# A change to a kernel

A Trainium2 kernel in raw Bass. Each change is traced through the code before it is run; then its result is given, and at the end why.

## The inputs

From the reference program:

~~~python
D_MODEL = 1024
BATCH = 1
SEQ = 256
DEPTH = 2
GRID_W = 64
CTX_LEN = 256
HEAD_DIM = 64
MIX_HEADS = D_MODEL // HEAD_DIM
A_Q_HEADS = MIX_HEADS // 2
A_KV_HEADS = A_Q_HEADS // 4
B_Q_HEADS = MIX_HEADS - A_Q_HEADS
B_KV_HEADS = B_Q_HEADS // 4
WINDOW = 128
BLOCK = 128
NA_ROWS = 8
NA_COLS = 16
NA_QCOLS = 16
NA_KCOLS = NA_QCOLS + NA_COLS
C_HEADS = D_MODEL // (2 * HEAD_DIM)
C_V_DIM = 2 * HEAD_DIM
D_FF = 4 * D_MODEL
ROPE_THETA = 10000.0
EPS = 1e-6
A_QW = A_Q_HEADS * HEAD_DIM
A_KVW = A_KV_HEADS * HEAD_DIM
B_QW = B_Q_HEADS * HEAD_DIM
B_KVW = B_KV_HEADS * HEAD_DIM
EVEN_WIDTHS = (A_QW, A_KVW, A_KVW, B_QW, B_KVW, B_KVW)
EVEN_IN = A_QW + 2 * A_KVW + B_QW + 2 * B_KVW
EVEN_OUT = A_QW + B_QW
C_QKW = C_HEADS * 2 * HEAD_DIM
C_VW = C_HEADS * C_V_DIM
ODD_IN = 2 * C_QKW + C_VW
MLA_HEADS = D_MODEL // 2 // HEAD_DIM
MLA_NOPE = 64
MLA_ROPE = 32
MLA_QK = MLA_NOPE + MLA_ROPE
MLA_V = HEAD_DIM
Q_LORA = 3 * D_MODEL // 8
KV_LORA = D_MODEL // 4
Q_BLOCK = 128
def setup_inputs(seed=0):
    out = dict(first_inputs(seed))
    for name, value in second_inputs(seed + 1).items():
        if name != "x":
            out[name + "_2"] = value
    return out
def setup_inputs(seed=0):
    import zlib
    import numpy as np
    out = dict(_drawn_inputs(seed))
    spreads = {}
    factors = {'norm1_g': 3.989,
     'a_sink': 8.0,
     'b_rpb': 8.0,
     'lam_q1': 8.0,
     'subln_g': 3.911,
     'attn_norm_2': 4.921,
     'g_cq_2': 8.0,
     'g_ckv_2': 8.0,
     'g_mla_q_2': 8.0,
     'g_mla_k_2': 8.0,
     'g_dil_q_2': 8.0,
     'g_dil_k_2': 8.0,
     'ffn_norm_2': 2.846,
     'conv_b_2': 5.841}
    for name, (base, spread) in spreads.items():
        noise = np.random.default_rng([zlib.crc32(name.encode()), seed]).standard_normal(out[name].shape)
        drawn = base * np.exp(spread * noise) if base else spread * noise
        out[name] = jnp.asarray(drawn.astype(out[name].dtype))
    for name, factor in factors.items():
        out[name] = (out[name] * factor).astype(out[name].dtype)
    return out
~~~

## The kernel

This version passes the check below. Parts that the changes do not touch are left out, as marked.

~~~python
from contextlib import ExitStack
import math
import numpy as np
import concourse.bass as bass
from concourse import mybir
F32 = mybir.dt.float32
F32R = mybir.dt.float32r
I32 = mybir.dt.int32
ALU = mybir.AluOpType
ACT = mybir.ActivationFunctionType
AX_X = mybir.AxisListType.X
P = 128
D = 1024
KT = D // P
N = 256
TB = N // P
HD = 64
PW = 256
BANKS = 8
RAW = 6
SPLIT = 4
# ... lines 22 to 40 left out
ROWS = {}
# ... lines 42 to 47 left out
CONST = {}
# ... lines 49 to 54 left out
GROUPS = 4
GW = P // GROUPS
# ... lines 57 to 89 left out
        self.n, self.name, self.layer, self.k0, self.kts, self.c0, self.cols = n, name, layer, k0, kts, c0, cols
        self.kt_lo, self.col_lo = kt_lo, col_lo
        self.direct = direct
        self.users = []
        self.s = self.pool = self.low = None
class Unit:
    def __init__(self, kind, key, layer=0, panel=None, n=0, t=None, tb=0, i=0, g=0, c=0, up=0, ft=None, what=None,
                 job=None, map=0, wide=False, rope=False, src=None, dst=None, kts=0, width=0, name=None, gain=None,
                 shift=None, scale=None, gate=None, group=None, four=None, st=None):
        self.kind, self.key, self.layer, self.panel = kind, key, layer, panel
        self.n, self.t, self.tb, self.i, self.g, self.c, self.up, self.ft = n, t, tb, i, g, c, up, ft
        self.what, self.job, self.map, self.wide, self.rope = what, job, map, wide, rope
        self.src, self.dst, self.kts, self.width, self.name, self.gain = src, dst, kts, width, name, gain
        self.shift, self.scale, self.gate, self.group = shift, scale, gate, group
        self.st = st
        self.four = four
        self.u = None
        self.chunks, self.splits = [], []
def plan():
    units, panels, index = [], [], {}
    def add(kind, key=None, **fields):
# ... lines 111 to 115 left out
    def panel(name, layer, k0, kts, c0, cols=PW):
# ... lines 117 to 136 left out
    def norm(name, layer, width, gain, shift=None, scale=None, src="H", dst="AT", kts=KT):
        add("stat", ("stat", name, layer), name=name, layer=layer, width=width, gain=gain, shift=shift, scale=scale,
            src=src, dst=dst, kts=kts)
    def factored(name, layer, gain, width=N):
# ... lines 141 to 188 left out
    def mlp(layer, wide, later=(), first=None, after=None):
# ... lines 190 to 210 left out
    def project_out(name, layer, gate, wide, after=None):
# ... lines 212 to 233 left out
    for kind in "AB":
        for h in range(0, 8, 2):
            for b in range(TB):
                jobs += [job(kind=kind, layer=0, h=h + i, b=b, keys=512) for i in range(2)]
            for b in range(TB):
# ... lines 239 to 247 stand in the diff
    norm("n1", 1, 2 * N, "norm1_g", shift=0, scale=1)
    first = panel("odd_w_in", 0, 0, KT, 0)
    turns = ada_in_gap(10, 11)
    for i in range(4):
        for part in range(3):
# ... lines 253 to 270 left out
    st = factored("attn", 0, "attn_norm", 2 * N)
    mlp(1, False, after=st)
    for l in range(2):
# ... lines 274 to 331 left out
        after = factored("attn", 1, "attn_norm") if l == 0 else None
        ffn_up(0, range(4))
        for g, pairs in enumerate(groups):
            if g + 1 < len(groups):
                ffn_up(g + 1, range(1))
            for n in range(4):
# ... lines 338 to 340 left out
                if after is not None and g == len(groups) - 1 and n:
                    prepare(after, n - 1)
            if g + 1 < len(groups):
                ffn_up(g + 1, range(1, groups[g + 1]))
# ... lines 345 to 351 stand in the diff
        direct = name in ("ada_w", "w_uq_2", "w_ukv_2")
        if name in ("w_uq_2", "w_ukv_2"):
            parts = [(0, kts, 0, cols)]
        elif name in ("ada_w", "even_w_in", "odd_w_in") or (name == "w_in_2" and c0 >= 2 * PW):
            parts = [(k, kts // 2, 0, cols) for k in (0, kts // 2)]
        else:
            parts = [(0, kts, c, P) for c in (0, P)]
        for kt_lo, kn, col_lo, cn in parts:
# ... lines 360 to 362 left out
    for pos, x in enumerate(units):
        if x.kind not in ("post", "tail", "apply", "mix", "soft", "flush", "prep", "rstd", "final"):
            x.u = u
            u += 1
        if x.panel is not None:
            x.chunks = of_panel[x.panel]
            if x.wide:
                x.chunks = x.chunks[x.t:x.t + 1]
            for c in x.chunks:
                c.users.append(pos)
        if x.kind in ("ada_row", "ada"):
# ... lines 374 to 386 stand in the diff
        if x.kind == "relu2" or (x.kind == "conv" and x.up):
            x.hid = count["hid"]
            count["hid"] += 1
            if x.kind == "relu2":
# ... lines 391 to 408 left out
    at, lows = -1, [0, 0]
    for i, c in enumerate(split):
        c.s = i
        if i >= SPLIT:
            at = max(at, split[i - SPLIT].users[-1])
        before = [d for d in chunks[:max(0, c.n - RAW + 1)] if d.direct]
        loaded = before[-1].users[-1] if before else -1
        if loaded > at and before[-1].name != "ada_w":
            at = loaded
        elif loaded > at:
            at = min(loaded + 14, c.users[0] - 2)
        put_at = at
        while put_at + 2 < c.users[0] and units[put_at + 1].kind in ("stat", "apply", "prep"):
# ... lines 422 to 428 stand in the diff
            at = 0
        units[at].splits.append(c)
    return units, chunks, index
def two_block_kernel(nc, A, out_h):
    units, chunks, index = plan()
# ... lines 434 to 436 left out
    with ctx:
        def sb(name, shape, dt=F32):
            return ctx.enter_context(nc.sbuf_tensor(name, shape, dt))
        def sem(name):
            return ctx.enter_context(nc.semaphore(name))
        raw = sb("raw", [P, RAW, KT * P])
        parts = sb("parts", [P, SPLIT, 2, KT * P], F32R)
        H = sb("H", [P, KT, 2 * N])
        WORK = sb("WORK", [P, KT, 2 * N])
        with nc.sbuf_tensor("QT", [P, 16 * 512], F32) as QT:
            pass
        AT = sb("AT", [P, 2, KT, 2 * N], F32R)
# ... lines 449 to 452 left out
        PR = sb("PR", [P, 4, 512])
        with nc.sbuf_tensor("ROT", [P, 2, 512], F32) as ROT:
            pass
        PT = sb("PT", [P, 2, 512])
        LNV = sb("LNV", [P, 512])
        RSTD = sb("RSTD", [P, 2, 512])
        NWS = sb("NWS", [P, 16])
        TAB = sb("TAB", [P, 8, 384])
        CON = sb("CON", [P, CONST_W])
        PAR = sb("PAR", [P, PACK_W])
        ROW = sb("ROW", [P, ROWS_W])
        MOD = sb("MOD", [P, 2, 48, 2])
        GS = sb("GS", [P, 2, KT, 2])
        CS = sb("CS", [P, KT, GW])
        ADR = sb("ADR", [P, 2, PW])
# ... lines 468 to 476 left out
        DEN = sb("DEN", [P, 8])
# ... lines 478 to 483 left out
        RSS = sb("RSS", [P, 16])
# ... lines 485 to 498 stand in the diff
        NLAM = sb("NLAM", [P, 1])
        bank = ctx.enter_context(nc.psum_tensor("bank", [P, BANKS, 512], F32))
        HOT = TOK[0:32, 8192:8704]
        LOGS = TOK[0:8, 8704:9216]
        DROW = TOK[0:8, 9216:9728]
        FLIP = TOK[:, 0:8 * 384]
        RB = TOK[0:32, 9728:9736]
        RPAD = TOK[0:96, 9744:9744 + P]
        bank_filled = sem("bank_filled")
        bank_drained = [sem(f"bank_drained{b}") for b in range(BANKS)]
        chunk_in = [sem(f"chunk_in{s}") for s in range(RAW)]
        high_ready = sem("high_ready")
        low_ready = [sem("low_ready_vector"), sem("low_ready_pool")]
        norm_high = sem("norm_high")
# ... lines 513 to 516 left out
        root_turned = sem("root_turned")
        head_high = sem("head_high")
# ... lines 519 to 524 stand in the diff
        cs_cleared = sem("cs_cleared")
        silu_done = sem("silu_done")
# ... lines 527 to 535 left out
        sines_done = sem("sines_done")
        squares_ready = sem("squares_ready")
# ... lines 538 to 544 stand in the diff
        nm_ready = sem("nm_ready")
        comb_ready = sem("comb_ready")
# ... lines 547 to 562 left out
        def filled(eng, u):
            eng.wait_ge(bank_filled, u + 1)
        def consumed(eng, u):
            eng.wait_ge(bank_drained[u % BANKS], u // BANKS + 1)
# ... lines 567 to 570 left out
        ident = CON[:, 0:P]
# ... lines 572 to 581 left out
        KRF = PT[0:32, 1, 0:N]
# ... lines 583 to 634 left out
        def turned_part(x, part):
            return turned_o_to(x)[:, part]
        conv_hid = [index[("conv", x.layer, x.key[2], x.i, 1)].hid for x in units if x.kind == "conv"]
        diff_jobs = [x.job for x in units if x.kind == "value" and x.job["kind"] == "D"]
# ... lines 639 to 646 stand in the diff
            return QS[:, 8 * j["b"] + j["h"]:8 * j["b"] + j["h"] + 1]
        def out_place(j):
# ... lines 649 to 794 left out
        def resid_wait(pe, x, kt):
            if x.group is None:
                layer = {"even_w_out": 0, "odd_w_out": 1, "w_out_2": 2 + x.layer}[x.key[1]]
                if layer == 1:
                    consumed(pe, index[("turn_o", layer, kt // 2)].u)
                else:
                    pe.wait_ge(head_low, fours_done(layer, kt))
            elif x.group[0] == "relu2":
                y = index[x.group + (kt // 2, kt % 2 if x.wide else None)]
                pe.wait_ge(hid_ready, y.hid + 1)
            else:
                pe.wait_ge(hid_ready, index[x.group + (kt // 2, 1)].hid + 1)
# ... lines 807 to 838 left out
        def chunk_part(c, part):
            return parts[:, c.s % SPLIT, part, 0:c.kts * c.cols]
# ... lines 841 to 870 stand in the diff
                    landed(eng, c)
                    eng.wait_ge(high_ready, c.s + 1)
                    ng.tensor_tensor(chunk_part(c, 1), chunk_raw(c), chunk_part(c, 0).bitcast(F32), ALU.subtract)\
                        .then_inc(low_ready[pool], 1)
        def hidden(x, part):
# ... lines 876 to 878 left out
            lo = x.g % 2 * N
# ... lines 880 to 893 left out
        def h_tile_unit(pos, kt):
            for y in reversed(units[:pos]):
                if y.kind == "resid" and y.n == kt // 2 and (y.t is None or y.t == kt % 2):
                    return y
                if y.kind == "stat" and y.dst == "H":
                    return y
            return None
# ... lines 901 to 906 stand in the diff
                                                   if y.kind != "turn_o"):
                    run = before[-8:] if units[before[-1]].wide else before[-4:]
                    per = KT // len(run)
                    for i, q in enumerate(run[1:]):
# ... lines 911 to 917 left out
        def _(sp):
            sp.dma_start(PAR[:, :], A["pack"]).then_inc(pack_in, 16)
            for n, c in enumerate(chunks):
                if n == 2:
                    sp.dma_start(CON[:, :], A["const"]).then_inc(const_in, 16)
                if n == RAW:
                    sp.dma_start(H[:, :, 0:N], A["x_t"].rearrange("(k p) t -> p k t", p=P)).then_inc(small_in, 16)
                    sp.dma_start(H[:, :, N:2 * N], A["ctx_t"].rearrange("(k p) t -> p k t", p=P)).then_inc(small_in, 16)
                if n >= RAW:
# ... lines 927 to 929 left out
                    else:
                        sp.wait_ge(low_ready[old.pool], old.low + 1)
                sp.dma_start(chunk_raw(c).rearrange("p (k c) -> p k c", k=c.kts),
                             weight(c.name, c.layer, c.k0, c.kts, c.c0, c.cols)).then_inc(chunk_in[n % RAW], 16)
# ... lines 934 to 940 left out
        def _(pool):
            steps = [0]
            def step(ins):
                steps[0] += 1
                ins.then_inc(gstep, 1)
# ... lines 946 to 969 left out
            for i, (name, wid) in enumerate((("g_mla_q", QK), ("g_mla_k", QK), ("g_dil_q", HD), ("g_dil_k", HD))):
                for l in range(2):
                    at = ROWS[name] + l * wid
                    for half in range(1 if wid == QK else 2):
                        pool.dma_start(GC[HD * half:HD * half + HD, i, l:l + 1],
                                       A["rows"][at:at + HD].rearrange("(c o) -> c o", o=1)).then_inc(columns_in, 16)
            consumed(pool, index[("dil_row",)].u)
            pool.dma_start(dil_rows, DROW).then_inc(dil_out, 16)
            for pos, x in enumerate(units):
                if x.kind == "stat" and x.kts == KT:
                    for kt in range(1, x.summed):
# ... lines 981 to 983 left out
                        ins = nc.gpsimd.tensor_tensor(SQ[:, 0, 0:x.width], SQ[:, 0, 0:x.width], SQ[:, kt, 0:x.width],
                                                      ALU.add)
                        if kt < x.summed - 1:
# ... lines 987 to 995 stand in the diff
                    if x.layer == 0 and x.n == 2:
# ... lines 997 to 1016 left out
        def _(act):
            steps = [0]
            def step(ins):
                steps[0] += 1
                ins.then_inc(astep, 1)
            def settle():
                act.wait_ge(astep, steps[0])
            def copy(o, i):
                return nc.scalar.activation(o, i, ACT.Copy)
# ... lines 1026 to 1032 left out
            def hidden_high(x):
                act.wait_ge(sq_ready, x.hid + 1)
                copy(hidden(x, 0), hidden_exact(x)).then_inc(hid_high, 1)
            def high_parts(x):
                for c in x.splits:
# ... lines 1038 to 1040 left out
                    copy(chunk_part(c, 0), chunk_raw(c)).then_inc(high_ready, 1)
# ... lines 1042 to 1051 left out
            for pos, x in enumerate(units):
                k = x.kind
                b = bank[:, x.u % BANKS, :] if x.u is not None else None
                if k == "ada_row":
                    filled(act, x.u)
# ... lines 1057 to 1062 stand in the diff
                    nc.scalar.activation(LE[:, :], b[:, 0:2], ACT.Exp).then_inc(lam_exp, 1)
                elif k == "prep":
                    st = x.st
                    lo, hi = raw_cols(st)
# ... lines 1067 to 1070 left out
                    for kt in prep_tiles(x):
                        if st.width == 2 * N:
                            step(nc.scalar.activation(SQ[:, kt, N:2 * N], H[:, kt, 0:N], ACT.Square,
                                                      scale=par("final_g", kt)))
                            settle()
                        nc.scalar.activation(SQ[:, kt, 0:N], H[:, kt, 0:N], ACT.Square).then_inc(squares_ready, 1)
# ... lines 1077 to 1079 left out
                elif k == "rstd":
# ... lines 1081 to 1083 left out
                    if st.width == 2 * N:
# ... lines 1085 to 1093 left out
                        nc.scalar.activation(RSTD[:, st.n % 2, N:2 * N], RSTD[:, st.n % 2, N:2 * N], ACT.Exp,
                                             scale=-0.5).then_inc(final_rstd, 1)
# ... lines 1096 to 1101 left out
                elif k == "turn_r":
                    filled(act, x.u)
                    copy(RT[:, x.layer, :], b[:, 0:N].rearrange("p (t c) -> p t c", t=TB)[:, :, 0])\
                        .then_inc(bank_drained[x.u % BANKS], 1)
                elif k == "stat" and x.dst == "RAW":
                    pass
                elif k == "stat":
                    for kt in range(x.squared, x.kts):
                        square(pos, x, kt)
                    if not exp_set:
                        act.preload_act_table_set("natural_log_exp_and_others")
                        exp_set = True
# ... lines 1114 to 1119 left out
                    if x.n >= 2 and stats_by_n[x.n - 2].dst == "RAW":
                        consumed(act, last_scaled(stats_by_n[x.n - 2]).u)
                    elif x.n >= 2:
                        all_normed(act, stats_by_n[x.n - 2])
                    nc.scalar.activation(RSTD[:, x.n % 2, 0:x.width], LNV[:, 0:x.width], ACT.Exp, scale=-0.5)\
# ... lines 1125 to 1138 stand in the diff
                                    ins = nc.scalar.activation(AT[:, 0, kt, lo:hi], WORK[:, kt, lo:hi], ACT.Identity,
                                                               bias=MOD[:, x.layer, x.shift * KT + kt, v:v + 1])
                                ins.then_inc(norm_high, 1)
                elif k == "tok" and not x.rope:
# ... lines 1143 to 1160 left out
                    ins.then_inc(bank_drained[x.u % BANKS], 1)
# ... lines 1162 to 1190 left out
                elif k == "turn_p":
# ... lines 1192 to 1205 left out
                    copy(to, src).then_inc(bank_drained[x.u % BANKS], 1)
                elif k == "value" and x.four or k == "flush":
                    if k == "value":
                        filled(act, x.u)
                        copy(ROOTS[:, x.c % 2, :], b[:, N:2 * N]).then_inc(root_turned, 1)
                    if k == "flush" or x.job["j"] != first_four[x.job["layer"]]:
                        y = last_four[x.layer] if k == "flush" else fours[x.c - 1]
                        consumed(act, y.u)
                        copy(four_to(y, 0), OUT[:, y.c % 4, :]).then_inc(head_high, 1)
# ... lines 1215 to 1219 left out
                elif k == "relu2":
                    if x.relu == 0:
                        act.wait_ge(turn_ready, 1)
                        for half, sign in ((0, -1.0), (1, 1.0)):
                            step(nc.scalar.activation(MC[:, :, half, :], ANG[:, 1, :, :], ACT.Sin))
                            ins = nc.scalar.activation(MS[:, :, half, :], ANG[:, 0, :, :], ACT.Sin, scale=sign)
                            if half:
# ... lines 1227 to 1233 stand in the diff
                    nc.scalar.activation(PR[:, x.relu % 4, :], b, ACT.Relu).then_inc(bank_drained[x.u % BANKS], 1)
                    if late is not None:
# ... lines 1236 to 1245 left out
                elif k == "turn_k":
                    filled(act, x.u)
                    for tb in range(TB):
# ... lines 1249 to 1252 left out
                        else:
                            ins.then_inc(bank_drained[x.u % BANKS], 1)
                elif k == "mq":
                    filled(act, x.u)
                    copy(TOK[:, 0:1536].rearrange("p (t c) -> p t c", t=TB)[:, :, x.n * PW:(x.n + 1) * PW],
                         b.rearrange("p (t c) -> p t c", t=TB)).then_inc(bank_drained[x.u % BANKS], 1)
# ... lines 1259 to 1325 left out
        def _(dve):
            steps = [0]
            def step(ins):
                steps[0] += 1
                ins.then_inc(vstep, 1)
# ... lines 1331 to 1335 left out
            step(V.scalar_tensor_tensor(cs, cs, 1.0, par("c", 0, 16).rearrange("p (a b) -> p a b", b=2), ALU.add,
                                        ALU.mult))
# ... lines 1338 to 1343 stand in the diff
                               ("g_ckv", 2 * KVT, 16.0)):
# ... lines 1345 to 1437 left out
            for pos, x in enumerate(units):
                k = x.kind
                b = bank[:, x.u % BANKS, :] if x.u is not None else None
                drained = bank_drained[x.u % BANKS] if x.u is not None else None
                if k == "ada":
                    filled(dve, x.u)
                    bias = par("ada_b", 48 * x.layer + 2 * x.n, 2).rearrange("p (a b) -> p a b", b=1)
                    parts = b[:, 0:2 * P].rearrange("p (t g i) -> p t i g", t=2, g=GROUPS)[:, :, 0:2, :]
                    if x.c:
                        consumed(dve, ada_turns[x.c - 1].u)
                    step(V.tensor_reduce(ADS[:, :, :], parts, AX_X, ALU.add))
                    settle()
# ... lines 1450 to 1464 stand in the diff
                        .then_inc(drained, 1)
                elif k == "lam":
                    dve.wait_ge(lam_exp, 1)
                    V.scalar_tensor_tensor(NLAM[:, 0:1], LE[:, 1:2], -LAM_INIT, LE[:, 0:1], ALU.add, ALU.subtract)\
                        .then_inc(drained, 1)
                elif k == "prep":
                    st = x.st
                    lo, hi = raw_cols(st)
                    for kt in prep_tiles(x):
                        dve.wait_ge(raw_high, st.raw + kt + 1)
                        V.scalar_tensor_tensor(AT[:, 1, kt, lo:hi], H[:, kt, 0:N], raw_gain(st, kt),
                                               AT[:, 0, kt, lo:hi].bitcast(F32), ALU.mult, ALU.subtract)\
                            .then_inc(mod_ready, 1)
                elif k == "rstd":
                    st = x.st
                    p, sums = st.n % 2, bank[:, st.u % BANKS, :]
                    last = bank_drained[st.u % BANKS]
# ... lines 1482 to 1484 left out
                    if st.width == 2 * N:
# ... lines 1486 to 1489 left out
                        V.tensor_tensor(LNV[:, N:2 * N], sums[:, N:2 * N], LNV[:, 0:N], ALU.mult).then_inc(final_var, 1)
# ... lines 1491 to 1496 left out
                elif k == "latent":
                    filled(dve, x.u)
                    r = rstd_of(x.norm)
                    if x.n < 2:
                        V.tensor_tensor(CQ[:, 2 * x.n:2 * x.n + 2, :], b.rearrange("p (a t) -> p a t", a=2),
                                        over_tokens(r, 2), ALU.mult).then_inc(drained, 1)
                    else:
                        step(V.tensor_tensor(CQ[:, 4, :], b[:, 0:N], r, ALU.mult))
                        V.tensor_tensor(KRF, b[0:32, N:2 * N], r[0:32, :], ALU.mult).then_inc(drained, 1)
# ... lines 1506 to 1511 left out
                elif k == "stat":
                    parts = x.width // N
# ... lines 1514 to 1523 left out
                    newton(RSTD[:, x.n % 2, 0:x.width], b[:, 0:x.width], eps[:, e:e + 1], LNV[:, 0:x.width])\
# ... lines 1525 to 1531 stand in the diff
                                                         RSTD[:, x.n % 2, v * N:(v + 1) * N], ALU.mult, ALU.mult)
                            if x.dst == "AT":
# ... lines 1534 to 1541 stand in the diff
                    f = tok_even if x.layer == 0 else tok_odd
                    if x.rot >= 2:
# ... lines 1544 to 1565 left out
                    ins.then_inc(drained, 1)
# ... lines 1567 to 1708 left out
                elif k == "conv":
# ... lines 1710 to 1716 left out
                    for i in range(2):
# ... lines 1718 to 1722 left out
                        else:
                            ins.then_inc(drained, 1)
# ... lines 1725 to 1744 left out
        def _(pe):
            MM = nc.tensor.matmul
# ... lines 1747 to 1752 stand in the diff
                return ins
            def of_chunk(x, view, kt, c0, w):
                for c in x.chunks:
                    if c.kt_lo <= kt < c.kt_lo + c.kts and c.col_lo <= c0 < c.col_lo + c.cols:
                        at = (kt - c.kt_lo) * c.cols + c0 - c.col_lo
# ... lines 1758 to 1774 stand in the diff
                    else:
                        pe.wait_ge(squares_ready, x.square + kt + 1)
# ... lines 1777 to 1796 stand in the diff
                        last = MM(bank[GW * j:GW * j + GW, x.u % BANKS, 0:PW], CS[:, kt, :], exact(x, kt, 0, PW),
                                  start=kt < GROUPS, stop=kt >= KT - GROUPS, tile_position=(0, GW * j))
                elif k == "ada":
                    consumed(pe, ada_rows[x.c].u)
                    for t in range(2):
                        last = nc.tensor.transpose(b[:, t * P:(t + 1) * P], ADR[:, x.c % 2, t * P:(t + 1) * P], ident)
                elif k == "dil_row":
                    pe.wait_ge(tables_in, LOADS_SMALL)
                    last = MM(bank[0:8, x.u % BANKS, :], RB, HOT, start=True, stop=True)
                elif k == "flip":
# ... lines 1807 to 1810 left out
                    last = MM(b, CON[:, CONST["flip"]:CONST["flip"] + P], FLIP[:, x.i * 512:x.i * 512 + 512],
                              start=True, stop=True)
                elif k == "lam":
# ... lines 1814 to 1820 stand in the diff
                        last = split_product(b[:, tb * PW:(tb + 1) * PW], x, KT, 0, PW,
                                             lambda kt, part: AT[:, part, kt, t0:t0 + P], False,
                                             normed if k == "tok" else lambda kt: None)
                elif k == "turn_r":
                    consumed(pe, x.st.u)
                    r = rstd_of(x.st)
# ... lines 1827 to 1838 stand in the diff
                elif k == "turn_k":
                    consumed(pe, index[("latent", x.layer, 2)].u)
                    for tb in range(TB):
                        last = nc.tensor.transpose(b[:, 32 * tb:32 * tb + 32], KRF[:, tb * P:(tb + 1) * P],
                                                   ident[0:32, 0:32])
                elif k in ("mq", "mkv"):
# ... lines 1845 to 1847 left out
                    for tb in range(TB):
                        last = kloop(b[:, tb * PW:(tb + 1) * PW],
# ... lines 1850 to 1888 left out
                elif k == "value":
# ... lines 1890 to 1894 left out
                    for i, v in enumerate(vals):
                        last = MM(b[:, 0:v.shape[1]], PT[:, j["j"] % 2, i * P:(i + 1) * P], v,
                                  start=i == 0, stop=i == len(vals) - 1)
                elif k == "turn_o":
# ... lines 1899 to 1902 left out
                    for o, i in turn_o_pairs(x, b):
                        last = nc.tensor.transpose(o, i, ident)
                elif k in ("relu2", "conv", "resid"):
                    w = 2 * N if x.wide else N
# ... lines 1907 to 1916 stand in the diff
def _tiles(a):
# ... lines 1918 to 1928 left out
         _tiles(x["norm2_g"]), _tiles(x["final_g"][None]), _tiles(x["attn_norm_2"]), _tiles(x["ffn_norm_2"]),
# ... lines 1930 to 1949 left out
~~~

## The check

Each version is built for the chip and then run in the instruction-level simulator with its race detector on. The run must end, and the outputs must be finite and agree with the reference within bounds. A version can fail by a data race, a semaphore race, a deadlock, NaN or inf, wrong values, a read of memory that it has not written, or a refusal by the build. The simulator fills memory that was never written with NaN and refuses most reads of bytes that still belong to an earlier tile.

## Change 1, to the kernel above

~~~diff
--- before.py
+++ after.py
@@ -239,9 +239,9 @@
                 jobs += [job(kind="C" + kind, layer=0, h=h + i, b=b, keys=256) for i in range(2)]
     attention(jobs, list(ada(0, (2, 3, 4, 5))) + list(ada(1, (0, 1))))
     project_out("even_w_out", 0, 2, True)
+    norm("n2", 0, 2 * N, "norm2_g", shift=3, scale=4)
     for i in range(6):
         add("flip", ("flip", "dil", i), what="dil", i=i)
-    norm("n2", 0, 2 * N, "norm2_g", shift=3, scale=4)
     first = panel("mlp_w1", 0, 0, KT, 0)
     turns = ada_in_gap(8, 9)
     mlp(0, True, turns, first)
@@ -345,7 +345,7 @@
         st = after
     u = 0
     count = dict(mod=0, square=0, scaled=0, hid=0, rot=0, rope=0, post=0, conv=0, comb=0, sumsq=0, mid=0, rstd=0, nm=0,
-                 statn=0, mod_pool=0, sums=0, relu=0, ada_row=0, ada=0)
+                 statn=0, sums=0, relu=0, ada_row=0, ada=0)
     chunks, of_panel = [], []
     for name, layer, k0, kts, c0, cols in panels:
         mine = []
@@ -374,13 +374,12 @@
             x.c = count[x.kind]
             count[x.kind] += 1
         if x.kind == "stat":
-            x.mod, x.mod_pool = count["mod"], count["mod_pool"]
+            x.mod = count["mod"]
             x.no_sum = count["sums"]
             x.summed = 6 if x.width == 2 * N else 4
             x.square = count["square"]
             x.n = count["statn"]
-            count["mod"] += x.kts // 2 if x.dst == "AT" else x.kts
-            count["mod_pool"] += x.kts // 2 if x.dst == "AT" else 0
+            count["mod"] += x.kts
             count["sums"] += x.kts == KT
             count["square"] += x.kts
             count["statn"] += 1
@@ -422,7 +421,7 @@
             put_at += 1
         at = put_at
         assert at < c.users[0]
-        c.pool = int(c.name == "w_up_2" and c.col_lo == 0)
+        c.pool = 0
         c.low = lows[c.pool]
         lows[c.pool] += 1
         if at < 0:
@@ -485,14 +484,15 @@
         LSS = sb("LSS", [P, 16])
         POS = sb("POS", [P, TB], I32)
         POSF = sb("POSF", [P, TB])
-        ANG = sb("ANG", [P, 2, 2, 16])
-        KRD = sb("KRD", [P, 2, 2, 16])
+        ANG = PT[:, 0, 0:64].rearrange("p (i t c) -> p i t c", i=2, t=2)
+        KRD = PT[:, 0, 64:128].rearrange("p (i t c) -> p i t c", i=2, t=2)
         MC = sb("MC", [P, TB, 2, 16])
         MS = sb("MS", [P, TB, 2, 16])
         MCG = sb("MCG", [P, 2, 2, TB, 2, 16])
         MSG = sb("MSG", [P, 2, 2, TB, 2, 16])
         GC = sb("GC", [P, 4, 2])
         QS = sb("QS", [P, 16])
+        Z = sb("Z", [P, P], F32R)
         LV = sb("LV", [64, 4])
         LP = sb("LP", [64, 2])
         LE = sb("LE", [P, 2])
@@ -519,6 +519,7 @@
         head_low = sem("head_low")
         columns_in = sem("columns_in")
         sines_ready = sem("sines_ready")
+        zero_ready = sem("zero_ready")
         pack_in = sem("pack_in")
         const_in = sem("const_in")
         small_in = sem("small_in")
@@ -538,7 +539,6 @@
         rstd_ready = sem("rstd_ready")
         scaled = sem("scaled")
         mod_ready = sem("mod_ready")
-        mod_pool_ready = sem("mod_pool_ready")
         sum_ready = sem("sum_ready")
         hid_ready = sem("hid_ready")
         rope_done = sem("rope_done")
@@ -639,8 +639,10 @@
         total = 0
         for x in stats_by_n:
             if x.dst == "AT":
-                x.scaled = total
-                total += KT * (x.width // N)
+                x.scaled_at = []
+                for kt in range(KT):
+                    x.scaled_at.append(total)
+                    total += 1 if x.shift is not None and x.width == 2 * N and kt % 2 else x.width // N
         def scale_of(j):
             return HD ** -0.5
         def query_root(j):
@@ -841,30 +843,26 @@
         def landed(eng, c):
             eng.wait_ge(chunk_in[c.n % RAW], 16 * (c.n // RAW + 1))
         def tile_normed(eng, st, kt):
-            if st.dst != "AT":
-                eng.wait_ge(mod_ready, st.mod + kt + 1)
-            elif kt % 2:
-                eng.wait_ge(mod_pool_ready, st.mod_pool + kt // 2 + 1)
-            else:
-                eng.wait_ge(mod_ready, st.mod + kt // 2 + 1)
+            eng.wait_ge(mod_ready, st.mod + kt + 1)
         def all_normed(eng, st):
             tile_normed(eng, st, st.kts - 1)
-            if st.dst == "AT":
-                tile_normed(eng, st, st.kts - 2)
-        def norm_low(eng, ng, st, kt):
-            n = st.width // N
-            for v in range(n):
-                eng.wait_ge(scaled, st.scaled + kt * n + v + 1)
-                eng.wait_ge(norm_high, st.scaled + kt * n + v + 1)
-                lo, hi = v * N, v * N + N
+        def whole(st, kt):
+            return st.shift is not None and st.width == 2 * N and kt % 2
+        def norm_parts(st, kt):
+            n = 1 if whole(st, kt) else st.width // N
+            w = st.width // n
+            return [(v, st.scaled_at[kt] + v + 1, v * w, v * w + w) for v in range(n)]
+        def norm_low(st, kt):
+            for v, count, lo, hi in norm_parts(st, kt):
+                nc.vector.wait_ge(norm_high, count)
                 high = AT[:, 0, kt, lo:hi].bitcast(F32)
-                if st.shift is None or kt % 2:
-                    ins = ng.tensor_tensor(AT[:, 1, kt, lo:hi], WORK[:, kt, lo:hi], high, ALU.subtract)
+                if st.shift is None or whole(st, kt):
+                    ins = nc.vector.tensor_tensor(AT[:, 1, kt, lo:hi], WORK[:, kt, lo:hi], high, ALU.subtract)
                 else:
-                    ins = ng.scalar_tensor_tensor(AT[:, 1, kt, lo:hi], WORK[:, kt, lo:hi],
-                                                  MOD[:, st.layer, st.shift * KT + kt, v:v + 1], high,
-                                                  ALU.add, ALU.subtract)
-            ins.then_inc(mod_pool_ready if kt % 2 else mod_ready, 1)
+                    ins = nc.vector.scalar_tensor_tensor(AT[:, 1, kt, lo:hi], WORK[:, kt, lo:hi],
+                                                         MOD[:, st.layer, st.shift * KT + kt, v:v + 1], high,
+                                                         ALU.add, ALU.subtract)
+            ins.then_inc(mod_ready, 1)
         def low_parts(eng, ng, x, pool):
             for c in x.splits:
                 if c.pool == pool:
@@ -901,6 +899,9 @@
         early_squares = {}
         for pos, x in enumerate(units):
             if x.kind == "stat":
+                x.late_tiles = 0
+                if x.dst == "AT" and units[pos - 1].kind == "resid":
+                    x.late_tiles = 1 if x.width == 2 * N else 2
                 x.squared = (0 if x.src == "H" else x.kts) if x.dst != "RAW" else KT
                 before = [q for q in range(max(0, pos - 16), pos) if units[q].kind == "resid"]
                 if x.src == "H" and x.dst != "RAW" and before and all(y.kind in ("resid", "flip") for y in units[before[0]:pos]
@@ -987,9 +988,6 @@
                             step(ins)
                         else:
                             ins.then_inc(sum_ready, 1)
-                    if x.dst == "AT":
-                        for kt in range(1, KT, 2):
-                            norm_low(pool, nc.gpsimd, x, kt)
                 elif x.kind == "tok" and x.rope:
                     consumed(pool, x.u)
                     r = ROT[:, x.rot % 2, :].rearrange("p (t c) -> p t c", t=TB)
@@ -1057,6 +1055,10 @@
                     if x.c >= 2:
                         filled(act, ada_turns[x.c - 2].u)
                     copy(ADR[:, x.c % 2, :], bank[:, x.u % BANKS, 0:PW]).then_inc(bank_drained[x.u % BANKS], 1)
+                elif k == "flip" and x.what == "dil":
+                    filled(act, x.u)
+                    copy(TAB[:, :, :].rearrange("p h u -> p (h u)")[:, x.i * 512:x.i * 512 + 512], b)\
+                        .then_inc(bank_drained[x.u % BANKS], 1)
                 elif k == "lam":
                     act.wait_ge(setup_done, 1)
                     filled(act, x.u)
@@ -1125,14 +1127,16 @@
                         .then_inc(rstd_ready, 1)
                     if x.dst == "AT":
                         for kt in range(KT):
-                            for v in range(x.width // N):
-                                act.wait_ge(scaled, x.scaled + kt * (x.width // N) + v + 1)
-                                lo, hi = v * N, v * N + N
+                            for v, at, lo, hi in norm_parts(x, kt):
+                                act.wait_ge(scaled, at)
                                 if x.shift is None:
                                     ins = copy(AT[:, 0, kt, lo:hi], WORK[:, kt, lo:hi])
-                                elif kt % 2:
-                                    step(nc.scalar.activation(WORK[:, kt, lo:hi], WORK[:, kt, lo:hi], ACT.Identity,
-                                                              bias=MOD[:, x.layer, x.shift * KT + kt, v:v + 1]))
+                                elif whole(x, kt):
+                                    for w in range(2):
+                                        step(nc.scalar.activation(WORK[:, kt, w * N:w * N + N],
+                                                                  WORK[:, kt, w * N:w * N + N], ACT.Identity,
+                                                                  bias=MOD[:, x.layer, x.shift * KT + kt, w:w + 1],
+                                                                  scale=GS[:, x.n % 2, kt, w:w + 1]))
                                     settle()
                                     ins = copy(AT[:, 0, kt, lo:hi], WORK[:, kt, lo:hi])
                                 else:
@@ -1227,7 +1231,7 @@
                                 ins.then_inc(sines_ready, 1)
                             else:
                                 step(ins)
-                        exp_set = False
+                        act.preload_act_table_set("natural_log_exp_and_others")
                     filled(act, x.u)
                     if x.relu >= 4:
                         act.wait_ge(hid_ready, relus[x.relu - 4].hid + 1)
@@ -1338,6 +1342,7 @@
             settle()
             V.tensor_scalar(cs, cs, 0.5, None, ALU.mult).then_inc(silu_done, 1)
             dve.wait_ge(const_in, 16)
+            V.tensor_tensor(Z[:, :], ident, ident, ALU.subtract).then_inc(zero_ready, 1)
             dve.wait_ge(tables_in, LOADS_SMALL)
             for name, w, f in (("norm1_g", 16, 32.0), ("norm2_g", 16, 32.0), ("final_g", 8, 32.0),
                                ("attn_norm", 16, 32.0), ("ffn_norm", 16, 32.0), ("g_cq", 2 * QLT, math.sqrt(QLT * P)),
@@ -1450,15 +1455,13 @@
                     V.tensor_tensor(MOD[:, x.layer, 2 * x.n:2 * x.n + 2, :], ADS[:, :, :],
                                     bias.broadcast_to([P, 2, 2]), ALU.add).then_inc(drained, 1)
                 elif k == "flip":
-                    filled(dve, x.u)
                     tab = TAB[:, :, :].rearrange("p h u -> p (h u)")[:, x.i * 512:x.i * 512 + 512]
                     if x.what == "near":
+                        filled(dve, x.u)
                         near = CON[:, CONST["near"]:CONST["near"] + 64].rearrange("p (a c) -> p a c", a=1)
                         V.scalar_tensor_tensor(tab.rearrange("p (w c) -> p w c", c=64),
                                                b.rearrange("p (w c) -> p w c", c=64), 8.0,
                                                near.broadcast_to([P, 8, 64]), ALU.mult, ALU.add).then_inc(drained, 1)
-                    else:
-                        V.tensor_copy(tab, b).then_inc(drained, 1)
                 elif k == "dil_row":
                     filled(dve, x.u)
                     V.scalar_tensor_tensor(DROW, bank[0:8, x.u % BANKS, :], 8.0, LOGS, ALU.mult, ALU.add)\
@@ -1525,7 +1528,10 @@
                         .then_inc(drained, 1)
                     consumed(dve, x.u)
                     for kt in range(x.kts):
-                        for v in range(parts):
+                        if x.dst == "AT" and whole(x, kt):
+                            V.tensor_tensor(WORK[:, kt, :], H[:, kt, :], RSTD[:, x.n % 2, :], ALU.mult)\
+                                .then_inc(scaled, 1)
+                        for v in range(0 if x.dst == "AT" and whole(x, kt) else parts):
                             s = GS[:, x.n % 2, kt, v:v + 1] if x.scale is not None else gain_ap(x, kt)
                             ins = V.scalar_tensor_tensor(norm_dst(x, kt, v * N, (v + 1) * N),
                                                          norm_src(x, kt, x.width)[:, v * N:(v + 1) * N], s,
@@ -1534,8 +1540,10 @@
                                 ins.then_inc(scaled, 1)
                             elif v == parts - 1:
                                 ins.then_inc(mod_ready, 1)
-                        if x.dst == "AT" and kt % 2:
-                            norm_low(dve, V, x, kt - 1)
+                        if x.dst == "AT" and kt:
+                            norm_low(x, kt - 1)
+                    if x.dst == "AT":
+                        norm_low(x, KT - 1)
                 elif k == "tok" and x.rope:
                     filled(dve, x.u)
                     cols = PW if not (x.layer == 0 and x.n == 2) else P
@@ -1747,6 +1755,7 @@
             pe.wait_ge(memset_done, 8)
             pe.wait_ge(silu_done, 1)
             pe.wait_ge(const_in, 16)
+            pe.wait_ge(zero_ready, 1)
             def kloop(out, parts):
                 for i, (lhs, rhs) in enumerate(parts):
                     ins = MM(out, lhs, rhs, start=i == 0, stop=i == len(parts) - 1)
@@ -1758,17 +1767,17 @@
                         return view(c)[:, at:at + w]
             def exact(x, kt, c0, w):
                 return of_chunk(x, chunk_raw, kt, c0, w)
-            def split_product(out, x, kts, c0, w, other, weights_stay, ready):
-                for kt in range(kts):
+            def split_product(out, x, kts, c0, w, other, weights_stay, ready, at=None, opens=True, stops=True):
+                for kt in range(kts) if at is None else at:
                     ready(kt)
                     wh, wl = (of_chunk(x, lambda c, part=part: chunk_part(c, part), kt, c0, w) for part in range(2))
                     ah, al = other(kt, 0), other(kt, 1)
                     pairs = ((wh, ah), (wh, al), (wl, ah)) if weights_stay else ((ah, wh), (ah, wl), (al, wh))
                     for i, (stay, move) in enumerate(pairs):
-                        ins = MM(out, stay, move, start=kt == 0 and i == 0, stop=kt == kts - 1 and i == 2)
+                        ins = MM(out, stay, move, start=opens and kt == 0 and i == 0,
+                                 stop=kt == kts - 1 and i == 2 and stops)
                 return ins
-            def sums_of(x):
-                tiles = [0] + list(range(x.summed, KT)) if x.kts == KT else range(x.kts)
+            def sums_of(x, tiles):
                 for kt in tiles:
                     if x.kts == KT and kt == 0:
                         pe.wait_ge(sum_ready, x.no_sum + 1)
@@ -1777,20 +1786,85 @@
                     ins = MM(bank[:, x.u % BANKS, 0:x.width], ones[:, :], norm_squares(x, kt), start=kt == 0,
                               stop=kt == x.kts - 1)
                 return ins
+            def summed_tiles(x):
+                return [0] + list(range(x.summed, KT)) if x.kts == KT else list(range(x.kts))
+            def tiles_left(x):
+                return {0: summed_tiles(x), 1: [KT - 1], 2: [KT - 2, KT - 1]}[x.late_tiles]
+            def bank_free(x):
+                if x.u >= BANKS:
+                    consumed(pe, x.u - BANKS)
+            def weights_ready(x):
+                for c in x.chunks:
+                    if c.direct:
+                        landed(pe, c)
+                    else:
+                        pe.wait_ge(low_ready[c.pool], c.low + 1)
+            def column_product(x, c, kt, opens=True):
+                if x.kind == "tok":
+                    t0 = (x.tb + c) * P
+                    return split_product(bank[:, x.u % BANKS, c * PW:(c + 1) * PW], x, KT, 0, PW,
+                                         lambda kt, part: AT[:, part, kt, t0:t0 + P], False,
+                                         lambda kt: tile_normed(pe, x.norm, kt), [kt], opens, opens or c == 1)
+                w = 2 * N if x.wide else N
+                return split_product(bank[:, x.u % BANKS, c * N:c * N + w], x, KT, (x.t if x.wide else c) * P, P,
+                                     lambda kt, part: AT[:, part, kt, 0:w], True,
+                                     lambda kt: tile_normed(pe, x.norm, kt), [kt], opens, opens or c == 1)
+            def open_bank(x):
+                MM(bank[:, x.u % BANKS, :], Z[:, :], AT[:, 0, 0, :], start=True, stop=False)
+            def columns_of(x):
+                return range(1) if x.wide else range(2)
+            def side_by_side(x, y, z):
+                for i in range(KT + 2):
+                    for of, kt in ((x, i), (y, i), (z, i - 2)):
+                        if kt == 0:
+                            bank_free(of)
+                            weights_ready(of)
+                        if kt == 0 and of.kind == "tok":
+                            tile_normed(pe, of.norm, 0)
+                            open_bank(of)
+                        if 0 <= kt < KT:
+                            for c in columns_of(of):
+                                last = column_product(of, c, kt, of.kind != "tok")
+                            if kt == KT - 1:
+                                last.then_inc(bank_filled, 1)
+            def one_and_half(x, y):
+                for of in (x, y):
+                    bank_free(of)
+                    weights_ready(of)
+                tile_normed(pe, x.norm, 0)
+                open_bank(x)
+                for kt in range(KT):
+                    for c in range(2):
+                        last = column_product(x, c, kt, False)
+                    if kt == KT - 1:
+                        last.then_inc(bank_filled, 1)
+                    if kt % 2:
+                        column_product(y, 0, kt // 2)
+                for kt in range(KT // 2, KT):
+                    column_product(y, 0, kt)
+                for kt in range(KT):
+                    last = column_product(y, 1, kt)
+                last.then_inc(bank_filled, 1)
+            first_of = {}
+            for pos, x in enumerate(units):
+                if x.kind == "stat" and x.dst == "AT":
+                    n = 3 if x.width == 2 * N else 2
+                    users = [y for y in units[pos:pos + 24] if y.kind in ("tok", "relu2", "conv")][:n]
+                    first_of[users[0]] = users
+            together = {y for users in first_of.values() for y in users}
             for pos, x in enumerate(units):
                 if x.u is None or x.kind == "stat" and x.dst == "RAW":
                     continue
                 def normed(kt):
                     tile_normed(pe, x.norm, kt)
+                if x in together:
+                    if x in first_of:
+                        (side_by_side if len(first_of[x]) == 3 else one_and_half)(*first_of[x])
+                    continue
                 k = x.kind
                 b = bank[:, x.u % BANKS, :]
-                if x.u >= BANKS:
-                    consumed(pe, x.u - BANKS)
-                for c in x.chunks:
-                    if c.direct:
-                        landed(pe, c)
-                    else:
-                        pe.wait_ge(low_ready[c.pool], c.low + 1)
+                bank_free(x)
+                weights_ready(x)
                 if k == "ada_row":
                     for kt in range(KT):
                         j = kt % GROUPS
@@ -1814,7 +1888,7 @@
                     pe.wait_ge(setup_done, 1)
                     last = MM(b[:, 0:2], ones[0:64, :], LP[:, :], start=True, stop=True)
                 elif k == "stat":
-                    last = sums_of(x)
+                    last = sums_of(x, tiles_left(x))
                 elif k in ("tok", "dil"):
                     for tb in range(2):
                         t0 = ((x.tb if k == "tok" else 0) + tb) * P
@@ -1827,12 +1901,17 @@
                     for tb in range(TB):
                         last = nc.tensor.transpose(b[:, tb * P:(tb + 1) * P], r[:, tb * P:(tb + 1) * P], ident)
                 elif k == "latent":
-                    for i in range(2 if x.n < 2 else 1):
-                        if x.n == 0 and i == 1:
-                            consumed(pe, x.norm.u - BANKS)
-                            sums_of(x.norm).then_inc(bank_filled, 1)
-                        last = split_product(b[:, i * N:(i + 1) * N], x, KT, i * P, P,
-                                             lambda kt, part: AT[:, part, kt, 0:N], True, normed)
+                    if x.n == 0:
+                        normed(0)
+                        open_bank(x)
+                    for tiles in ([range(6), range(6, KT)] if x.n == 0 else [range(KT)]):
+                        if tiles[0]:
+                            bank_free(x.norm)
+                            sums_of(x.norm, summed_tiles(x.norm)).then_inc(bank_filled, 1)
+                        for i in range(2 if x.n < 2 else 1):
+                            last = split_product(b[:, i * N:(i + 1) * N], x, KT, i * P, P,
+                                                 lambda kt, part: AT[:, part, kt, 0:N], True, normed, tiles,
+                                                 x.n > 0, x.n > 0 or i == 1)
                     if x.n == 2:
                         last = split_product(bank[0:32, x.u % BANKS, N:2 * N], x, KT, P, 32,
                                              lambda kt, part: AT[:, part, kt, 0:N], True, normed)
@@ -1907,10 +1986,16 @@
                     kts = x.kts if k == "resid" else KT
                     act_in = HID if k == "resid" and x.src == "HID" else AT
                     lo = x.g % 2 * N if act_in is HID and not x.wide else 0
+                    after = units[(pos + 1) % len(units)]
+                    early = k == "resid" and after.kind == "stat" and after.late_tiles
                     for c, i in enumerate((x.t,) if x.wide else (0, 1)):
-                        last = split_product(b[:, c * N:c * N + w], x, kts, i * P, P,
-                                             lambda kt, part: act_in[:, part, kt, lo:lo + w], True,
-                                             (lambda kt: resid_wait(pe, x, kt)) if k == "resid" else normed)
+                        for tiles in ([range(6), range(6, KT)] if early == 1 else [range(kts)]):
+                            if early == 1 and tiles[0] or early == 2 and c == 1:
+                                bank_free(after)
+                                sums_of(after, summed_tiles(after)[:-early])
+                            last = split_product(b[:, c * N:c * N + w], x, kts, i * P, P,
+                                                 lambda kt, part: act_in[:, part, kt, lo:lo + w], True,
+                                                 (lambda kt: resid_wait(pe, x, kt)) if k == "resid" else normed, tiles)
                 last.then_inc(bank_filled, 1)
 _WEIGHTS = ("ada_w", "even_w_in", "even_w_out", "odd_w_in", "odd_w_out", "mlp_w1", "mlp_w2", "w_in_2", "w_uq_2",
             "w_ukv_2", "w_out_2", "w_up_2", "w_down_2")
~~~

### Trace

1. The hunks in order.
 - The `n2` stat moves ahead of the six `dil` flips.
 - `mod_pool` and `mod_pool_ready` go, and `mod` counts every tile.
 - `c.pool = 0` for all split chunks.
 - `ANG` and `KRD` become views of `PT[:, 0, 0:128]`, and `Z` with `zero_ready` is new.
 - `scaled_at` replaces `x.scaled`.
 - `norm_low` runs only on the vector queue, with `whole` tiles.
 - `late_tiles` is new.
 - The pool queue loses its lows.
 - The scalar queue takes the `dil` flip copy, and applies the scale for whole tiles.
 - The activation set is preloaded straight after the sines.
 - The tensor queue gets `side_by_side`, `one_and_half`, `open_bank`, split `latent` loops and early sums inside `resid`.

2. Space. `ANG` and `KRD` each held 64 floats, 256 bytes, so 512 bytes are given up. `Z` is `[P, 128]` of 4 bytes, 512 bytes. The net change is zero.

3. Does every count agree for a 2N norm with a shift? `scaled_at` steps by 2 for even `kt` and by 1 for odd: 0, 2, 3, 5, 6, 8, 9, 11, total 12. The vector queue raises `scaled` twice for `kt` 0 and once for `kt` 1, by the full-width `tensor_tensor`. The scalar queue follows `norm_parts`: for `kt` 1 one entry, wait 3, columns 0 to 512, and one `norm_high`. For `kt` 7 it waits for 12. At N width `whole` is false and the step is 1 per tile, total 8. `norm_high` uses the same numbers, so both stay in step.

4. Is `mod` consistent? `norm_low` raises `mod_ready` once per tile, only on the last part: 8 per AT stat, matching `count["mod"] += x.kts`. Stats with another destination raise it once per tile at `v == parts - 1` or in `prep`. The lone `tile_normed(eng, st, st.kts - 1)` in `all_normed` covers earlier tiles, since one in-order queue raises them all.

5. `norm_low` drops the wait on `scaled`. Can it read `WORK` early? For an even tile the vector queue wrote `WORK` itself, and the Trainium skill's VectorE page says its drain does not make a same-engine read after write safe. However, `nc.vector.wait_ge(norm_high, count)` is met only after the scalar queue passed `act.wait_ge(scaled, at)` with the same count. For a whole tile the scalar queue rewrites `WORK`, calls `settle()`, copies, then raises `norm_high`; the low comes after that. No cycle arises: scale of `kt` is issued before the low of `kt - 1`, and `norm_low(x, KT - 1)` follows the loop.

6. Whole-tile arithmetic: `H * RSTD`, then Identity with `scale=GS[...]`, `bias=MOD[...]`. That is the same affine result as before, and the low subtracts without a second shift because `whole` selects `tensor_tensor`. Is `GS` complete when the scalar queue reads it? The first `scaled` it waits for comes from an instruction that itself reads `GS`, so the write is ordered ahead.

7. Two column groups now interleave in one bank. The skill's PSUM page states that a starting matmul clears the written-bits of the whole 2 KiB bank. With `start` on each half, the second would wipe the first half's bits. `open_bank` issues one start over 512 columns with `Z`; both halves then run with `opens` false and add to zero. Wide `relu2` has a single 512-column group and starts itself. In `one_and_half`, `y` takes column 0 for tiles 0 to 3 at `kt` 1, 3, 5, 7, then 4 to 7, and only then column 1, so column 0 is complete before the second start.

8. Who wrote `Z` and the moving operand? `V.tensor_tensor(Z[:, :], ident, ident, ALU.subtract)` follows `dve.wait_ge(const_in, 16)`, and the tensor queue waits `zero_ready`. `AT[:, 0, 0, :]` spans 512 columns. For 2N norms `tile_normed(of.norm, 0)` covers both halves. For the N-wide norm and `latent`, the upper half holds earlier full-width results, written in the 2N layers, so no NaN enters. Later writers of that half come after the consumers of this bank.

9. `side_by_side` trips: `i` 0 gives x0, y0; `i` 2 gives x2, y2, z0; `i` 7 finishes x and y; `i` 9 finishes z with tile 7. `bank_filled` rises x, y, z, so their `u` must be consecutive. The lines that place the gap `ada` units are partly left out. The printed calls put `turns = ada_in_gap(8, 9)` ahead of `mlp`, before the first user, and hand `turns` on as later work.

10. Could z's weights depend on x being drained? A split chunk waits for its slot four back. With two split chunks per panel, that is the last output panel, whose users precede the stat. The `ada_w` branch can give `c.users[0] - 2`; for the first norm its value depends on lines left out, and so does the split's place inside the unit. Nothing printed shows a cycle.

11. Early sums. At 2N, `summed` is 6, tiles are [0, 6, 7]; inside the last `resid`, before its tiles 6 and 7, sums 0 and 6 run, and the stat adds 7 with the stop. Square 6 is scheduled at the last `resid` and needs only the previous output tile. The `put_at` loop pushes a weight split that would wait there for that same `resid` onto the stat, now directly behind. At N, [0, 4, 5] run before the second half and [6, 7] at the stat. The two groups lie in different banks.

12. The flips on the scalar queue: `filled(act, x.u)`, copy, drain increment. Earlier readers of `TAB` feed attention, whose results feed the output products ahead of the flips on the tensor queue, so the fill orders the overwrite. Later readers are ordered behind the drain through bank reuse. Six flips, two `ada_row` units and three users exceed eight banks, but the drains depend on no later product.

13. `latent` for `n == 0`: tiles 0 to 5 for both halves, the sums, then tiles 6 and 7. `bank_filled` rises for the stat before this unit, as its smaller `u` requires. The squares come from `prep`, independent of this bank.

14. `ANG` in `PT`: attention also fills `PT`. The sines run at `x.relu == 0`, after the first attention and before the next. Where `ANG` is written ahead of `turn_ready` is left out. `KRF` already lies in `PT` beside the `turn_k` work, which suits `KRD`.

15. Forecast. No certain fault follows from the printed lines. The riskiest new access is the interleaved accumulation in one bank, closed by `open_bank` after `tile_normed(of.norm, 0)`. The remaining doubt is the `ANG` lifetime and the placement of z's split. A pass is the likelier result.

Verdict before the run: it passes the check (chance of passing: 62 in 100).

### Result

The version read memory that it had not written, or went out of bounds.

~~~text
RuntimeError: Attempt to read data for sbuf tensor AT (id: 11) accessed memory that's potentially conflicting with
  - QT (line 445, 
~~~

## Trying a fix

The message, cut after "line 445,", refuses a read of `AT` whose bytes conflict with `QT`. `QT` is released before `AT` is allocated; both take 16 * 512 = 2 * 8 * 512 floats per partition, so they likely share an address. The added `open_bank` reads all 512 columns of `AT[:, 0, 0, :]`. An N-wide norm writes only columns 0 to 255. Columns 256 to 511 then likely still hold attention's `QT` data, not the earlier norm results that step 8 supposes. Multiplying by `Z` does not excuse the read. A repair that swaps this operand for another plain 512-column slice needs those columns finite and owned. Every `open_bank` call follows `weights_ready`, and `chunk_part(x.chunks[0], 0)` is `F32R` with at least 512 columns. Changing the helper mends its calls in `side_by_side`, `one_and_half` and `latent` together.

~~~diff
--- before.py
+++ after.py
@@ -1811,5 +1811,5 @@
                                      lambda kt: tile_normed(pe, x.norm, kt), [kt], opens, opens or c == 1)
             def open_bank(x):
-                MM(bank[:, x.u % BANKS, :], Z[:, :], AT[:, 0, 0, :], start=True, stop=False)
+                MM(bank[:, x.u % BANKS, :], Z[:, :], chunk_part(x.chunks[0], 0)[:, 0:512], start=True, stop=False)
             def columns_of(x):
                 return range(1) if x.wide else range(2)
~~~

Beside `Z`, the opening product now reads only split weights already awaited through `low_ready`, whose lows were computed from those highs. Their slot cannot be replaced before the unit's later products on the same queue. The product stays zero over all 512 columns, and no count or space total changes. Remaining doubt lies in a second fault hidden by the first, such as the lifetime of `ANG` in `PT` or the early sums. A pass is likelier. Chance of passing: 72 in 100.

The patched version passed the check.

The pass bears out that the refused reads came through `open_bank`; which call was refused first stays open, and the patched version was not run on a chip. The patch cures the read by changing the operand, adds no wait and keeps the interleaved products. The slot lifetime in the forecast and the full chunk width rest partly on left-out lines. The `tile_normed` and `normed(0)` waits ahead of `open_bank` no longer guard its operand; the products wait for themselves.

## Why change 1 failed

The check's own rule decides: most reads, the operands of a plain product among them, may take bytes only through the tensor that last wrote them, whatever factor multiplies them. Before the change no opening product existed. The products on an N-wide norm read `AT[:, part, kt, 0:N]` or token slices within those columns, so they touched only columns that the norm had written.

On a chip (not run) finite leftover floats times the zeros of `Z` give zero, so by this arithmetic only the checker objects.

The trace in hindsight. Step 8 asked the right question and answered it wrongly: "the upper half holds earlier full-width results, written in the 2N layers, so no NaN enters". It tested only for NaN, not for which tensor wrote last. The empty `with` around `QT`, directly above `AT = sb("AT", [P, 2, KT, 2 * N], F32R)`, was the printed clue. The step's next sentence, on later writers, looked the wrong way in time: the writer that matters came before.

Step 13 went through `latent` without checking the width of its opening operand. Step 15 took `open_bank` after `tile_normed(of.norm, 0)` to close the interleaved accumulation, but that call stands in `side_by_side`, which serves the 2N norms. At N width the waits are `tile_normed(x.norm, 0)` in `one_and_half` and `normed(0)` in `latent`, and they vouch for only 256 of the 512 columns that `open_bank` reads.

To carry over. When an added instruction reads a wider slice than those around it, even only to multiply by zero, check which tensor last wrote every column, including tensors whose empty `with` block lets the next allocation reuse their bytes.
